# A change to a kernel

A Trainium2 kernel in Tile for eight cores. Each change is traced through the code before it is run; then its result is given, and at the end why.

## The inputs

From the reference program:

~~~python
D_MODEL = 1024
BATCH = 1
SEQ = 256
DEPTH = 2
N_HEADS = 4
HEAD_DIM = 64
V_DIM = 2 * HEAD_DIM
ATTN_QK = N_HEADS * 2 * HEAD_DIM
ATTN_V = N_HEADS * V_DIM
ROPE_THETA = 10000.0
Q_BLOCK = 128
CONV_CH = 512
CONV_K = 31
CONV_PAD = (CONV_K - 1) // 2
IN_SPLITS = (ATTN_QK, 2 * ATTN_QK, 2 * ATTN_QK + ATTN_V,
             2 * ATTN_QK + ATTN_V + 2 * CONV_CH)
IN_COLS = 2 * ATTN_QK + ATTN_V + 2 * CONV_CH + 2 * D_MODEL
D_FF = 2816
N_EXPERTS = 8
TOP_K = 2
D_EXPERT = 3584
N_DENSE = (DEPTH + 1) // 2
N_MOE = DEPTH // 2
PLE_DIM = 256
EPS = 1e-6
kernel_name = "hybrid_diffattn_conformer_moe_encoder"
_drawn_inputs = setup_float32
def setup_float32(seed: int = 0) -> dict:
    key = jax.random.key(0)
    ks = iter(jax.random.split(key, 40))
    def w(shape, fan_in):
        return jax.random.normal(next(ks), shape, jnp.float32) * (fan_in ** -0.5)
    def gain(shape):
        return 1.0 + 0.02 * jax.random.normal(next(ks), shape, jnp.float32)
    def bias(shape, scale=0.02):
        return scale * jax.random.normal(next(ks), shape, jnp.float32)
    return {
        "x": jax.random.normal(next(ks), (BATCH, SEQ, D_MODEL), jnp.float32),
        "p": jax.random.normal(next(ks), (DEPTH, BATCH, SEQ, PLE_DIM), jnp.float32),
        "g_mix": gain((DEPTH, D_MODEL)),
        "w_in": w((DEPTH, D_MODEL, IN_COLS), D_MODEL),
        "lam": 0.1 * jax.random.normal(next(ks), (DEPTH, 4, HEAD_DIM), jnp.float32),
        "g_subln": gain((DEPTH, V_DIM)),
        "w_attn_out": w((DEPTH, ATTN_V, D_MODEL), ATTN_V),
        "conv_w": w((DEPTH, CONV_K, CONV_CH), CONV_K),
        "conv_b": bias((DEPTH, CONV_CH)),
        "conv_ln_g": gain((DEPTH, CONV_CH)),
        "conv_ln_b": bias((DEPTH, CONV_CH)),
        "w_conv_out": w((DEPTH, CONV_CH, D_MODEL), CONV_CH),
        "w_o": w((DEPTH, D_MODEL, D_MODEL), D_MODEL),
        "g_ffn": gain((DEPTH, D_MODEL)),
        "w_ff_gu": w((N_DENSE, D_MODEL, 2 * D_FF), D_MODEL),
        "w_ff_down": w((N_DENSE, D_FF, D_MODEL), D_FF),
        "w_router": w((N_MOE, D_MODEL, N_EXPERTS), D_MODEL),
        "b_router": bias((N_MOE, N_EXPERTS), 0.01),
        "we_gu": w((N_MOE, N_EXPERTS, D_MODEL, 2 * D_EXPERT), D_MODEL),
        "we_down": w((N_MOE, N_EXPERTS, D_EXPERT, D_MODEL), D_EXPERT),
        "g_ple": gain((DEPTH, D_MODEL)),
        "w_ple_gate": w((DEPTH, D_MODEL, D_MODEL), D_MODEL),
        "w_ple_proj": w((DEPTH, PLE_DIM, D_MODEL), PLE_DIM),
        "g_final": gain((D_MODEL,)),
    }
def setup_float32(seed=0):
    import zlib
    import numpy as np
    out = dict(_drawn_inputs(seed))
    spreads = {}
    factors = {'g_subln': 12.343,
     'conv_ln_g': 5.968,
     'conv_ln_b': 13.487,
     'b_router': 39.6,
     'g_ple': 54.07,
     'g_final': 8.339,
     'g_ffn': 4.422}
    for name, (base, spread) in spreads.items():
        noise = np.random.default_rng([zlib.crc32(name.encode()), seed]).standard_normal(out[name].shape)
        drawn = base * np.exp(spread * noise) if base else spread * noise
        out[name] = __import__('jax').numpy.asarray(drawn.astype(out[name].dtype))
    for name, factor in factors.items():
        out[name] = (out[name] * factor).astype(out[name].dtype)
    return out
def setup_inputs():
    return {k: jnp.asarray(v).astype(jnp.bfloat16) for k, v in setup_float32(0).items()}
~~~

## The kernel

This version passes the check below. Parts that the changes do not touch are left out, as marked.

~~~python
import math
import numpy as np
import concourse.bass as bass
from concourse import mybir
F32, F16, BF, I32 = mybir.dt.float32, mybir.dt.float16, mybir.dt.bfloat16, mybir.dt.int32
AF, ALU, AX = mybir.ActivationFunctionType, mybir.AluOpType, mybir.AxisListType
RG = [list(range(8))]
EPS = 1e-6
KB = 1024
def input_shard_spec():
    A = ("core_a", "core_b", "hbm")
    return {
        "p": (None, None, A, None),
        "w_attn_out": (None, None, A),
        "w_conv_out": (None, None, A),
        "w_o": (None, None, A),
# ... lines 17 to 26 stand in the diff
    perm = np.zeros((128, 128), np.float32)
    for d in range(128):
        if d % 64 < 32:
            perm[d + 32, d] = -1.0
        else:
            perm[d - 32, d] = 1.0
    tri = np.triu(np.ones((128, 128), np.float32), 1)
    iota = np.broadcast_to(np.arange(256, dtype=np.float32), (128, 256))
# ... lines 35 to 41 stand in the diff
    out = outs[0]
    c16_np, cs_np = _consts()
    c16_d = nc.inline_tensor(np.ascontiguousarray(c16_np), name="c16_tab")
    cs_d = nc.inline_tensor(np.ascontiguousarray(cs_np), name="cs_tab")
    oh_d = nc.inline_tensor(np.eye(8, dtype=np.float32), name="onehot_tab")
    pid = nc.partition_id()
    head, qb = pid // 2, pid % 2
    from contextlib import ExitStack
    es = ExitStack()
    with es:
        cp = es.enter_context(tc.sbuf_pool(name="cp", bufs=1))
        big = es.enter_context(tc.sbuf_pool(name="big", bufs=1))
        wk = es.enter_context(tc.sbuf_pool(name="wk", bufs=1))
        tp = es.enter_context(tc.sbuf_pool(name="tp", bufs=12))
        pp = es.enter_context(tc.psum_pool(name="pp", bufs=1))
        bank = [0, 8]
        def ps(shape, dt=F32, tag=None):
            if tag is None:
                tag = f"ps{bank[0] % bank[1]}"
                bank[0] += 1
            return pp.tile(shape, dt, name="ps", tag=tag)
        loads = []
        def load(o, i, depth=4):
            ins_ = nc.sync.dma_start(out=o, in_=i)
            if len(loads) >= depth:
                tc.add_manual_dep(
                    ins_.ins,
                    loads[-depth].ins.name,
                    mybir.DependencyInfo(mybir.DependencyClass.Sync, mybir.DependencyReason.DATA),
                    reason="pace",
                )
            loads.append(ins_)
            return ins_
# ... lines 75 to 83 stand in the diff
            t = tp.tile(shape, F32, name="rt", tag="t")
            y = tp.tile(shape, F32, name="ry", tag="t")
            for a, b in ((0.703952253, 0.703952253 * 2.38924456), (0.5, 1.5)):
                V.tensor_tensor(t[:], cur, cur, ALU.mult)
                V.scalar_tensor_tensor(t[:], t[:], -a, s_[:], ALU.mult, ALU.mult)
                V.scalar_tensor_tensor(y[:], t[:], b, cur, ALU.add, ALU.mult)
                cur = y[:]
# ... lines 91 to 127 stand in the diff
                c0 = 0
                for off, c in subs:
# ... lines 130 to 142 stand in the diff
            w["wo"] = t
        def load_ple(i, o):
            t = big.tile([128, 8, 1024], BF, name=f"plg{i}", offset=o)
            v = ins["w_ple_gate"][i].rearrange("(k p) c -> p k c", p=128)
            for k in range(0, 8, 2):
                load(t[:, k : k + 2, :], v[:, k : k + 2, :])
            W[i]["plg"] = t
            t = big.tile([128, 2, 1024], BF, name=f"plp{i}", offset=o + 16 * KB)
# ... lines 151 to 156 stand in the diff
            for k in range(0, 8, 4):
                load(fgu[:, k : k + 4, s, :], fv[:, k : k + 4, bass.ds(pid * 352 + s * 2816, 352)])
        fdn = big.tile([128, 3, 1024], BF, name="fdn", offset=94 * KB)
        dv = ins["w_ff_down"][0]
        load(fdn[:, 0:2, :], dv[0:256, :].rearrange("(k p) c -> p k c", p=128))
        load(fdn[0:96, 2, :], dv[256:352, :])
        E = [dict(gu=[], dn=[]) for _ in range(2)]
        base, dbase = (0, 84 * KB), (56 * KB, 28 * KB)
        def load_gu(e, c):
            t = big.tile([128, 8, 2, 256], BF, name=f"gu{e}_{c}", offset=base[e] + c * 8 * KB)
            v = ins["we_gu"][0, e].rearrange("(k p) c -> p k c", p=128)
            for s in range(2):
                for k in range(0, 8, 4):
                    load(
                        t[:, k : k + 4, s, :],
                        v[:, k : k + 4, bass.ds(qb * 1792 + s * 3584 + c * 256, 256)],
                    )
            E[e]["gu"].append(t)
        def load_dn(e, c):
# ... lines 176 to 201 stand in the diff
        gsub = cp.tile([128, 2], F32, name="gsub")
# ... lines 203 to 214 stand in the diff
        lamp = big.tile([128, 4, 64], F32, name="lamp", offset=75 * KB)
        lv = lamr[:].rearrange("p (a t d) -> p a t d", t=2, d=64)
        V.tensor_tensor(lamp[:], lv[:, :, 0, :], lv[:, :, 1, :], ALU.mult)
# ... lines 218 to 234 stand in the diff
        diag = [make_diag(0), None]
# ... lines 236 to 242 stand in the diff
            V.tensor_copy(pT[:, i], p0[:])
        xT = cp.tile([128, 8, 32], F32, name="xT")
        p0 = ps([128, 8, 32], BF)
# ... lines 246 to 272 stand in the diff
            S.activation(sq[:], xT[:], AF.Square)
            xg = tp.tile([128, 8, 32], F32, name="nxg", tag="t")
            V.tensor_tensor(xg[:], xT[:], g.unsqueeze(2).to_broadcast([128, 8, 32]), ALU.mult)
            p0 = ps([128, 32])
            for k in range(8):
                mm(p0[:], onesb[:, 0, :], sq[:, k, :], k == 0, k == 7)
            r = rstd_from(p0[:], [128, 32])
            for d in dsts:
                V.tensor_tensor(d, xg[:], r[:].unsqueeze(1).to_broadcast([128, 8, 32]), ALU.mult)
        def mixer(i, cc, B, sems):
# ... lines 283 to 354 stand in the diff
            aT = wk.tile([128, 2, 128], F16, name="aT", tag="aT")
# ... lines 356 to 397 stand in the diff
                for k in range(8):
# ... lines 399 to 438 stand in the diff
                mm(p0[:], idf, rr[:, r, :, :], r == 0, r == 7)
            V.tensor_tensor(xT[:].rearrange("p k i -> p (k i)"), xT[:].rearrange("p k i -> p (k i)"), p0[:], ALU.add)
        def ple(i):
            w = W[i]
            pw = tp.tile([128, 8, 32], F32, name="pw", tag="t")
            p0 = ps([128, 8, 32])
            for m in range(8):
                for k in range(2):
                    mm(p0[:, m, :], w["plp"][:, k, m * 128 : m * 128 + 128], pT[:, i, k, :], k == 0, k == 1)
            S.copy(pw[:], p0[:])
            hp = wk.tile([128, 8, 32], F16, name="hp", tag="hp")
            norm_owner(gple(i), [hp[:]])
            p1 = ps([128, 8, 32])
            for m in range(8):
                for k in range(8):
                    mm(p1[:, m, :], w["plg"][:, k, m * 128 : m * 128 + 128], hp[:, k, :], k == 0, k == 7)
            th = tp.tile([128, 256], F32, name="pth", tag="t")
# ... lines 456 to 459 left out
        B0 = mixer_bufs(0)
# ... lines 461 to 465 left out
        with tc.collective(replica_groups=RG, shared_outs=outs_of(B0) + [hf[:], rr0[:], hT[1][:]], sems=8) as cc:
            sm_ = cc.sems
            mixer(0, cc, B0, sm_)
            norm_owner(gffn(0), [hs[:]])
            inc = cc.remote_dma_broadcast_einops(hf[:], hs[:], remote_sem=sm_[5], repeat="R p k i -> S p R k i")
            cc.wait_inc(sm_[5], inc, acquire=[hf[:]])
# ... lines 472 to 483 left out
            for m in range(8):
# ... lines 485 to 487 left out
                dst = part[:, :, m, :]
                src = p0[:].rearrange("p (s i) -> p s i", s=8)
                if m % 2:
                    V.tensor_copy(dst, src)
                else:
                    S.copy(dst, src)
            inc = cc.remote_dma_broadcast_einops(rr0[:], part[:], remote_sem=sm_[6], rearrange="R p S k i -> S p R k i")
            cc.wait_inc(sm_[6], inc, acquire=[rr0[:]])
            fold(rr0)
            ple(0)
            norm_owner(gmix(1), [hs1[:]])
            inc = cc.remote_dma_broadcast_einops(hT[1][:], hs1[:], remote_sem=sm_[7], repeat="R p k i -> S p R k i")
            cc.wait_inc(sm_[7], inc, acquire=[hT[1][:]])
        for c in range(7):
            load_gu(0, c)
        load_mixer(1)
        wr = cp.tile([128, 8, 8], BF, name="wr")
        load(wr[:], ins["w_router"][0].rearrange("(k p) e -> p k e", p=128))
        br = cp.tile([32, 8], BF, name="br")
        load(br[:], ins["b_router"][0].partition_broadcast(32))
        oh = cp.tile([128, 2, 8], F32, name="oh")
        for e in range(2):
            load(oh[:, e, :], oh_d[bass.ds(head * 2 + e, 1), :].rearrange("a e -> (a e)").partition_broadcast(128))
        wrf = cp.tile([128, 8, 8], F32, name="wrf")
        V.tensor_copy(wrf[:], wr[:])
        for c in range(7):
            load_dn(0, c)
        diag[1] = make_diag(1)
        B1 = mixer_bufs(1)
        htk = cp.tile([128, 2, 1024], F16, name="htk")
        LG = cp.tile([128, 2, 8], F32, name="LG")
        hsf = cp.tile([128, 8, 32], F32, name="hsf")
        hs2 = cp.tile([128, 8, 32], F16, name="hs2", tag="hs")
        hto = cp.tile([32, 1024], F16, name="hto", tag="row2k")
        lgo = cp.tile([32, 8], F32, name="lgo")
        with tc.collective(replica_groups=RG, shared_outs=outs_of(B1) + [htk[:], LG[:]], sems=7) as cc:
            sm_ = cc.sems
            mixer(1, cc, B1, sm_)
            norm_owner(gffn(1), [hs2[:], hsf[:]])
            pl = ps([32, 8])
            for k in range(8):
                mm(pl[:], hsf[:, k, :], wrf[:, k, :], k == 0, k == 7)
            V.tensor_tensor(lgo[:], pl[:], br[:], ALU.add)
            inc = cc.remote_dma_broadcast_einops(
                LG[:], lgo[:], remote_sem=sm_[5], repeat="R (a b) f -> S (R a) b f", sizes={"b": 2}
            )
            cc.wait_inc(sm_[5], inc, acquire=[LG[:]])
            p0 = ps([32, 1024], F16)
            for k in range(8):
                nc.tensor.transpose(p0[:, k * 128 : k * 128 + 128], hs2[:, k, :], idf)
            S.copy(hto[:], p0[:])
            inc = cc.remote_dma_broadcast_einops(
                htk[:], hto[:], remote_sem=sm_[6], repeat="R (a b) f -> S (R a) b f", sizes={"b": 2}
            )
            cc.wait_inc(sm_[6], inc, acquire=[htk[:]])
        for c in range(7):
            load_gu(1, c)
        mx8 = wk.tile([128, 2, 8], F32, name="mx8")
        lo = wk.tile([128, 2, 2], F32, name="lo")
# ... lines 547 to 601 left out
        for e in range(2):
            for b in range(2):
                t = wk.tile([128, 256], F16, name=f"sel{e}{b}")
                V.tensor_scalar(t[:], iota, pos[:, b, e : e + 1], msk[:, b, e : e + 1], ALU.is_equal, ALU.mult)
                sel[e][b] = t
                t2 = wk.tile([128, 256], F16, name="selw", tag="selw")
                V.tensor_scalar(t2[:], t[:], wt[:, b, e : e + 1], None, ALU.mult)
                p0 = ps([128, 2, 128], F16)
                for st in range(2):
                    nc.tensor.transpose(p0[:, st, :], t2[:, st * 128 : st * 128 + 128], idf)
                S.copy(swT[e][:, :, b, :], p0[:])
        yacc = [ps([128, 2, 256], tag=f"ps{4 + j}") for j in range(4)]
        bank[1] = 4
        def expert(e, N):
            NS = (N + 127) // 128
            gu, dn = E[e]["gu"], E[e]["dn"]
            xg = cp.tile([128, 8, N], F16, name="xg", tag="hT1")
            for k in range(0, 8, 2):
                p0 = ps([128, 2, N])
                for j in range(2):
# ... lines 622 to 628 stand in the diff
                for s in range(2):
                    for j in range(B):
                        for k in range(8):
                            c = (f + j) % 2 * 128
                            mm(p0[:, s, j, :], gu[(f + j) // 2][:, k, s, c : c + 128], xg[:, k, :], k == 0, k == 7)
                th = tp.tile([128, B, N], F32, name="eth", tag="t")
                S.activation(th[:], p0[:, 0], AF.Tanh, scale=0.5)
                V.scalar_tensor_tensor(th[:], th[:], 1.0, p0[:, 0], ALU.add, ALU.mult)
                V.scalar_tensor_tensor(act[:, f : f + B, :], th[:], 0.5, p0[:, 1], ALU.mult, ALU.mult)
            ysb = wk.tile([128, NS, 1024], F16, name="ysb", tag="ysb")
            rows = [min(128, N - st * 128) for st in range(NS)]
            if N % 128 in (0, 96):
                for st in range(NS):
                    for hh in range(2):
                        p0 = ps([rows[st], 512])
                        for f in range(14):
                            mm(
# ... lines 646 to 696 left out
        bank[1] = 8
# ... lines 698 to 701 left out
        with tc.collective(replica_groups=RG, shared_outs=[rr1[:], og[:]], sems=2) as cc:
            sm_ = cc.sems
            inc = cc.remote_dma_broadcast_einops(rr1[:], part[:], remote_sem=sm_[0], rearrange="R p S k i -> S p R k i")
            cc.wait_inc(sm_[0], inc, acquire=[rr1[:]])
# ... lines 706 to 712 left out
            inc = cc.remote_dma_broadcast_einops(
                og[:], oo[:], remote_sem=sm_[1], repeat="R (a b) f -> S (R a) b f", sizes={"b": 2}
            )
            cc.wait_inc(sm_[1], inc, acquire=[og[:]])
        nc.sync.dma_start(out=out[0].rearrange("(p b) f -> p b f", b=2), in_=og[:])
~~~

## The check

Each version is built for the chip and then run in the instruction-level simulator with its race detector on. The run must end, and the outputs must be finite and agree with the reference within bounds. A version can fail by a data race, a semaphore race, a deadlock, NaN or inf, wrong values, a read of memory that it has not written, or a refusal by the build. The simulator fills memory that was never written with NaN and refuses most reads of bytes that still belong to an earlier tile. Tile gives a tile its slot at its first write; tiles of one tag take their slots in the order in which the code first writes them, while other ready work may be reordered; a deadlock over slots is found when the kernel is built. The race detector takes semaphore waits and drains, with what follows from them, as order. Queue order serves between TensorE's matmuls and transposes, except in the row-tile case below; on another engine it does not order a compute instruction's write after an earlier compute instruction's read, whatever the distance. It also counts as data races, when nothing orders them, two engines on one PSUM bank and 32-partition quadrant, reads included; two matmuls from different row tiles of one tiling mode into one bank and quadrant; and two Pool instructions in which different Q7 cores both read or both write the same 16 partitions, the cores being counted from each operand's start partition. A wait on an engine's compute instruction covers its earlier compute instructions. Most reads of SBUF or PSUM bytes last written under another tensor's name are refused, padding included.

## Change 1, to the kernel above

~~~diff
--- before.py
+++ after.py
@@ -17,10 +17,8 @@
         "w_ff_down": (None, A, None),
         "we_gu": (None, ("core_a", "core_b"), None, None),
         "we_down": (None, ("core_a", "core_b"), "hbm", None),
-        "conv_w": (None, None, A),
-        "conv_b": (None, A),
-        "conv_ln_g": (None, A),
-        "conv_ln_b": (None, A),
+        "conv_w": (None, None, ("core_a", "core_b")),
+        "conv_b": (None, ("core_a", "core_b")),
     }
 def _consts():
     ident = np.eye(128, dtype=np.float32)
@@ -35,7 +33,7 @@
     inv = 10000.0 ** (-np.arange(0, 64, 2, dtype=np.float32) / 64)
     ang = np.arange(256, dtype=np.float32)[None, :] * inv[np.arange(128) % 32][:, None]
     cs = np.concatenate([np.cos(ang), np.sin(ang)], 1)
-    c16 = np.concatenate([ident, perm, tri, iota, cs], 1).astype(np.float16)
+    c16 = np.concatenate([ident, perm, tri, iota], 1).astype(np.float16)
     return c16, cs.astype(np.float16)
 def kernel(tc, ins, outs):
     nc = tc.nc
@@ -75,9 +73,9 @@
         def mm(o, l, r, start=True, stop=True):
             nc.tensor.matmul(o, lhsT=l, rhs=r, start=start, stop=stop)
         V, S, G = nc.vector, nc.scalar, nc.gpsimd
-        def rstd_from(src, shape):
+        def rstd_from(src, shape, eps=EPS):
             s_ = tp.tile(shape, F32, name="rs", tag="t")
-            V.tensor_scalar(s_[:], src, EPS, None, ALU.add)
+            V.tensor_scalar(s_[:], src, eps, None, ALU.add)
             yi = tp.tile(shape, I32, name="ryi", tag="t")
             V.tensor_scalar(yi[:], s_[:].bitcast(I32), -0.5, float(0x5F1FFFF9), ALU.mult, ALU.add)
             cur = yi[:].bitcast(F32)
@@ -91,37 +89,40 @@
             return y
         x = ins["x"][0]
         x_sb = big.tile([128, 2, 1024], BF, name="x_sb", offset=64 * KB)
-        for j in range(2):
-            load(x_sb[:, j, :], x[j * 128 : (j + 1) * 128, :])
-        c16 = cp.tile([128, 1152], F16, name="c16")
-        nc.scalar.dma_start(out=c16[:], in_=c16_d[:, :])
-        vrow = cp.tile([64, 128], BF, name="vrow")
-        V.memset(vrow[:], 0.0)
-        for nm, r0, n in (("g_mix", 0, 16), ("g_ffn", 16, 16), ("g_ple", 32, 16)):
-            nc.scalar.dma_start(out=vrow[r0 : r0 + n, :], in_=ins[nm].rearrange("i (k p) -> (i k) p", p=128))
-        nc.scalar.dma_start(out=vrow[48:56, :], in_=ins["g_final"].rearrange("(k p) -> k p", p=128))
-        nc.scalar.dma_start(out=vrow[56:58, :], in_=ins["g_subln"][:, :])
-        for nm, r0 in (("conv_b", 58), ("conv_ln_g", 60), ("conv_ln_b", 62)):
-            nc.scalar.dma_start(out=vrow[r0 : r0 + 2, 0:64], in_=ins[nm][:, :])
-        cwr = cp.tile([62, 64], BF, name="cwr")
-        nc.scalar.dma_start(out=cwr[:], in_=ins["conv_w"].rearrange("i j c -> (i j) c"))
+        c16 = cp.tile([128, 640], F16, name="c16")
+        vrow = cp.tile([80, 128], BF, name="vrow")
+        load(x_sb[:, 0, :], x[0:128, :])
+        nc.sync.dma_start(out=c16[:, 0:128], in_=c16_d[:, 0:128])
+        load(x_sb[:, 1, :], x[128:256, :])
+        nc.sync.dma_start(out=vrow[0:16, :], in_=ins["g_mix"].rearrange("i (k p) -> (i k) p", p=128))
+        warm = cp.tile([1, 8], F32, name="warm")
+        V.memset(warm[:], 0.0)
+        S.activation(warm[:], warm[:], AF.Tanh)
+        cwr = cp.tile([62, 128], BF, name="cwr")
+        G.dma_start(out=cwr[:], in_=ins["conv_w"].rearrange("i j c -> (i j) c"))
+        cs2 = cp.tile([128, 2, 384], F16, name="cs2")
+        csv = cs_d.rearrange("p (t n) -> p t n", t=2)
+        G.dma_start(out=vrow[16:32, :], in_=ins["g_ffn"].rearrange("i (k p) -> (i k) p", p=128))
+        G.dma_start(out=vrow[32:48, :], in_=ins["g_ple"].rearrange("i (k p) -> (i k) p", p=128))
+        G.dma_start(out=vrow[48:56, :], in_=ins["g_final"].rearrange("(k p) -> k p", p=128))
+        G.dma_start(out=vrow[56:58, :], in_=ins["g_subln"][:, :])
+        G.dma_start(out=vrow[58:60, :], in_=ins["conv_b"][:, :])
+        for nm, r0 in (("conv_ln_g", 60), ("conv_ln_b", 68)):
+            G.dma_start(out=vrow[r0 : r0 + 8, :], in_=ins[nm].rearrange("i (h p) -> (i h) p", p=128))
         lamr = big.tile([128, 512], BF, name="lamr", offset=74 * KB)
-        nc.scalar.dma_start(out=lamr[:], in_=ins["lam"].rearrange("i a d -> (i a d)").partition_broadcast(128))
+        G.dma_start(out=lamr[:], in_=ins["lam"].rearrange("i a d -> (i a d)").partition_broadcast(128))
         xo = cp.tile([32, 1024], BF, name="xo", tag="row2k")
-        load(xo[:], x[bass.ds(pid * 32, 32), :])
-        csq = cp.tile([128, 2, 128], F16, name="csq")
-        load(csq[:], cs_d.rearrange("p (t n) -> p t n", t=2)[:, :, bass.ds(qb * 128, 128)])
         W = [dict(), dict()]
         def load_mixer(i):
             w = W[i]
             win = ins["w_in"][i].rearrange("(k p) c -> p k c", p=128)
             o = 112 * KB
             for nm, n, subs in (
-                ("wu", 128, ((1536 + pid * 64, 64), (2048 + pid * 64, 64))),
+                ("wu", 256, ((2048 + head * 128, 128), (1536 + head * 128, 128))),
                 ("wk", 128, ((512 + head * 128, 128),)),
                 ("wq", 128, ((head * 128, 128),)),
                 ("wv", 128, ((1024 + head * 128, 128),)),
-                ("wg", 256, ((2560 + pid * 128, 128), (3584 + pid * 128, 128))),
+                ("wg", 256, ((3584 + pid * 128, 128), (2560 + pid * 128, 128))),
             ):
                 t = big.tile([128, 8, n], BF, name=f"{nm}{i}", offset=o)
                 o += 16 * n
@@ -130,13 +131,17 @@
                     load(t[:, :, c0 : c0 + c], win[:, :, bass.ds(off, c)])
                     c0 += c
                 w[nm] = t
+                if i == 0 and nm == "wu":
+                    load(cs2[:, :, 128:384], csv)
+                    load(cs2[:, :, 0:128], csv[:, :, bass.ds(qb * 128, 128)])
+                    load(c16[:, 128:640], c16_d[:, 128:640])
             t = big.tile([128, 4, 128], BF, name=f"ao{i}", offset=o)
             o += KB
             load(t[:], ins["w_attn_out"][i].rearrange("(k p) c -> p k c", p=128))
             w["ao"] = t
-            t = big.tile([64, 8, 128], BF, name=f"co{i}", offset=o)
-            o += 2 * KB
-            load(t[:], ins["w_conv_out"][i].rearrange("(k p) c -> p k c", p=64))
+            t = big.tile([128, 4, 128], BF, name=f"co{i}", offset=o)
+            o += KB
+            load(t[:], ins["w_conv_out"][i].rearrange("(k p) c -> p k c", p=128))
             w["co"] = t
             t = big.tile([128, 8, 128], BF, name=f"wo{i}", offset=o)
             load(t[:], ins["w_o"][i].rearrange("(k p) c -> p k c", p=128))
@@ -151,6 +156,7 @@
             load(t[:], ins["w_ple_proj"][i].rearrange("(k p) c -> p k c", p=128))
             W[i]["plp"] = t
         load_mixer(0)
+        load(xo[:], x[bass.ds(pid * 32, 32), :])
         fgu = big.tile([128, 8, 2, 352], BF, name="fgu", offset=100 * KB)
         fv = ins["w_ff_gu"][0].rearrange("(k p) c -> p k c", p=128)
         for s in range(2):
@@ -176,26 +182,51 @@
             t = big.tile([128, 2, 1024], BF, name=f"dn{e}_{c}", offset=dbase[e] + c * 4 * KB)
             load(t[:], ins["we_down"][0, e, c * 256 : (c + 1) * 256, :].rearrange("(k p) c -> p k c", p=128))
             E[e]["dn"].append(t)
+        hT = [
+            big.tile([128, 8, 8, 32], F16, name="hT0", offset=88 * KB),
+            cp.tile([128, 8, 8, 32], F16, name="hT1", tag="hT1"),
+        ]
+        def xprep():
+            for j in range(2):
+                ssq = wk.tile([128, 1], F32, name="ssq", tag=f"ssq{j}")
+                junk = big.tile([128, 1024], F16, name="junk", offset=72 * KB)
+                S.activation(junk[:], x_sb[:, j, :], AF.Square, scale=1.0 / 32, accum_out=ssq[:])
+                rst = rstd_from(ssq[:], [128, 1])
+                dg = big.tile([128, 128], F16, name=f"dg{j}", offset=68 * KB + j * 256)
+                V.tensor_scalar(dg[:], idf, rst[:], None, ALU.mult)
+                for kk in range(2):
+                    p0 = ps([128, 4, 128])
+                    for k in range(4):
+                        c = (kk * 4 + k) * 128
+                        mm(p0[:, k, :], x_sb[:, j, c : c + 128], dg[:])
+                    for k in range(4):
+                        src = p0[:, k, :].rearrange("p (r i) -> p r i", r=4)
+                        dst = hT[0][:, 4 * j : 4 * j + 4, kk * 4 + k, :]
+                        if k % 2:
+                            V.tensor_scalar(dst, src, gmix(0)[:, kk * 4 + k : kk * 4 + k + 1], None, ALU.mult)
+                        else:
+                            S.activation(dst, src, AF.Copy, scale=gmix(0)[:, kk * 4 + k : kk * 4 + k + 1])
         idf = c16[:, 0:128]
         permT = c16[:, 128:256]
         tri = c16[:, 256:384]
         iota = c16[:, 384:640]
-        cosk = c16[:, 640:896]
-        sink = c16[:, 896:1152]
         idb = cp.tile([128, 128], BF, name="idb")
         V.tensor_copy(idb[:], idf)
         onesb = cp.tile([128, 3, 128], BF, name="onesb")
         V.memset(onesb[:, 0, :], 1.0 / 1024)
         V.memset(onesb[:, 1, :], 1.0 / 128)
         V.memset(onesb[:, 2, :], 1.0)
-        onesf = cp.tile([64, 65], F32, name="onesf")
-        V.memset(onesf[:, 0:64], 1.0)
-        V.memset(onesf[:, 64:65], 1.0 / 512)
-        vec = cp.tile([128, 64], F32, name="vec")
-        p0 = ps([128, 64], BF)
-        nc.tensor.transpose(p0[:], vrow[:], idb[0:64, 0:64])
-        V.tensor_copy(vec[:], p0[:])
+        onesf = cp.tile([128, 128], F32, name="onesf")
+        G.memset(onesf[:], 1.0 / 512)
         gmix = lambda i: vec[:, i * 8 : i * 8 + 8]
+        vec = cp.tile([128, 80], F32, name="vec")
+        p0 = ps([128, 16], BF)
+        nc.tensor.transpose(p0[:], vrow[0:16, :], idb[0:16, 0:16])
+        V.tensor_copy(vec[:, 0:16], p0[:])
+        xprep()
+        p0 = ps([128, 80], BF)
+        nc.tensor.transpose(p0[:], vrow[:], idb[0:80, 0:80])
+        V.tensor_copy(vec[:, 16:76], p0[:, 16:76])
         gffn = lambda i: vec[:, 16 + i * 8 : 24 + i * 8]
         gple = lambda i: vec[:, 32 + i * 8 : 40 + i * 8]
         gfin = vec[:, 48:56]
@@ -203,12 +234,12 @@
         lam_init = [0.8 - 0.6 * math.exp(-0.3 * i) for i in range(2)]
         for i in range(2):
             V.tensor_scalar(gsub[:, i : i + 1], vec[:, 56 + i : 57 + i], 1.0 - lam_init[i], None, ALU.mult)
-        lnh = cp.tile([64, 4], F32, name="lnh")
-        V.tensor_scalar(lnh[:], vec[0:64, 60:64], 0.5, None, ALU.mult)
-        cw = cp.tile([64, 62], F32, name="cw")
-        p0 = ps([64, 62], BF)
+        lnh = cp.tile([128, 16], F32, name="lnh")
+        V.tensor_scalar(lnh[:], vec[:, 60:76], 0.5, None, ALU.mult)
+        cw = cp.tile([128, 62], F32, name="cw")
+        p0 = ps([128, 62], BF)
         nc.tensor.transpose(p0[:], cwr[:], idb[0:62, 0:62])
-        V.tensor_copy(cw[:], p0[:])
+        V.tensor_scalar(cw[:], p0[:], 0.5, None, ALU.mult)
         thr = cp.tile([1, 7], F32, name="thr")
         for j in range(7):
             V.memset(thr[:, j : j + 1], 32.0 * (j + 1) + 0.5)
@@ -218,17 +249,17 @@
         lams = cp.tile([128, 4], F32, name="lams")
         V.tensor_reduce(lams[:], lamp[:], AX.X, ALU.add)
         S.activation(lams[:], lams[:], AF.Exp)
-        lamt = cp.tile([128, 2], F32, name="lamt")
+        nlam = cp.tile([128, 2], F32, name="nlam")
         for i in range(2):
             V.scalar_tensor_tensor(
-                lamt[:, i : i + 1], lams[:, 2 * i : 2 * i + 1], lam_init[i], lams[:, 2 * i + 1 : 2 * i + 2], ALU.add, ALU.subtract
+                nlam[:, i : i + 1], lams[:, 2 * i + 1 : 2 * i + 2], -lam_init[i], lams[:, 2 * i : 2 * i + 1], ALU.add, ALU.subtract
             )
         def make_diag(i):
-            diag = cp.tile([64, 32, 64], BF, name="diag", tag="diag")
+            diag = cp.tile([128, 32, 128], BF, name="diag", tag="diag")
             G.tensor_tensor(
                 diag[:, 0:31, :],
-                idb[0:64, 0:64].unsqueeze(1).to_broadcast([64, 31, 64]),
-                cw[:, i * 31 : i * 31 + 31].unsqueeze(2).to_broadcast([64, 31, 64]),
+                idb[:].unsqueeze(1).to_broadcast([128, 31, 128]),
+                cw[:, i * 31 : i * 31 + 31].unsqueeze(2).to_broadcast([128, 31, 128]),
                 ALU.mult,
             )
             return diag
@@ -236,7 +267,7 @@
         pT = cp.tile([128, 2, 2, 32], BF, name="pT")
         for i in range(2):
             pr = wk.tile([32, 256], BF, name="pr", tag=f"pr{i}")
-            nc.scalar.dma_start(out=pr[:], in_=ins["p"][i, 0])
+            G.dma_start(out=pr[:], in_=ins["p"][i, 0])
             p0 = ps([128, 2, 32], BF)
             for k in range(2):
                 nc.tensor.transpose(p0[:, k, :], pr[:, k * 128 : k * 128 + 128], idb[0:32, 0:32])
@@ -246,27 +277,6 @@
         for k in range(8):
             nc.tensor.transpose(p0[:, k, :], xo[:, k * 128 : k * 128 + 128], idb[0:32, 0:32])
         V.tensor_copy(xT[:], p0[:])
-        hT = [
-            big.tile([128, 8, 8, 32], F16, name="hT0", offset=88 * KB),
-            cp.tile([128, 8, 8, 32], F16, name="hT1", tag="hT1"),
-        ]
-        for j in range(2):
-            ssq = wk.tile([128, 1], F32, name="ssq", tag=f"ssq{j}")
-            junk = big.tile([128, 1024], F16, name="junk", offset=72 * KB)
-            S.activation(junk[:], x_sb[:, j, :], AF.Square, scale=1.0 / 32, accum_out=ssq[:])
-            rst = rstd_from(ssq[:], [128, 1])
-            xn = big.tile([128, 1024], F16, name=f"xn{j}", offset=(68 + 2 * j) * KB)
-            V.tensor_scalar(xn[:], x_sb[:, j, :], rst[:], None, ALU.mult)
-            p0 = ps([128, 8, 128], F16)
-            for k in range(8):
-                nc.tensor.transpose(p0[:, k, :], xn[:, k * 128 : k * 128 + 128], idf)
-            for k in range(8):
-                src = p0[:, k, :].rearrange("p (r i) -> p r i", r=4)
-                dst = hT[0][:, 4 * j : 4 * j + 4, k, :]
-                if k % 2:
-                    V.tensor_scalar(dst, src, gmix(0)[:, k : k + 1], None, ALU.mult)
-                else:
-                    S.activation(dst, src, AF.Copy, scale=gmix(0)[:, k : k + 1])
         load_ple(0, 64 * KB)
         def norm_owner(g, dsts):
             sq = tp.tile([128, 8, 32], BF, name="nsq", tag="t")
@@ -283,72 +293,75 @@
             w = W[i]
             h = hT[i]
             hk = lambda k: h[:, :, k, :]
-            pa, pg = ps([64, 256]), ps([64, 256])
+            pg, pa = ps([128, 160]), ps([128, 160])
+            for t, c in ((pg, 0), (pa, 128)):
+                for k in range(8):
+                    mm(t[:], w["wu"][:, k, c : c + 128], h[:, bass.ds(qb * 3, 5), k, :], k == 0, k == 7)
+            zp = wk.tile([128, 208], F16, name="zp", tag="zp")
+            V.memset(zp[:], 0.0)
+            sg = tp.tile([128, 160], F32, name="sg", tag="t")
+            S.activation(sg[:], pg[:], AF.Tanh, scale=0.5)
+            V.scalar_tensor_tensor(zp[:, bass.ds(47 - qb * 32, 160)], sg[:], 1.0, pa[:], ALU.add, ALU.mult)
+            pqk = ps([128, 384])
             for k in range(8):
-                mm(pg[:], w["wu"][:, k, 64:128], hk(k), k == 0, k == 7)
+                mm(pqk[:, 128:384], w["wk"][:, k, :], hk(k), k == 0, k == 7)
             for k in range(8):
-                mm(pa[:], w["wu"][:, k, 0:64], hk(k), k == 0, k == 7)
-            sg = tp.tile([64, 256], F32, name="sg", tag="t")
-            S.activation(sg[:], pg[:], AF.Tanh, scale=0.5)
-            V.tensor_scalar(sg[:], sg[:], 0.5, 0.5, ALU.mult, ALU.add)
-            zp = wk.tile([64, 288], F16, name="zp", tag="zp")
-            V.memset(zp[:, 0:15], 0.0)
-            V.memset(zp[:, 271:288], 0.0)
-            V.tensor_tensor(zp[:, 15:271], sg[:], pa[:], ALU.mult)
-            pk, pq = ps([128, 256]), ps([128, 256])
-            for k in range(8):
-                mm(pk[:], w["wk"][:, k, :], hk(k), k == 0, k == 7)
-            for k in range(8):
-                mm(pq[:], w["wq"][:, k, :], hk(k), k == 0, k == 7)
-            k_sb = wk.tile([128, 256], F16, name="k_sb", tag="k_sb")
-            S.copy(k_sb[:], pk[:])
-            q_sb = wk.tile([128, 128], F16, name="q_sb", tag="q_sb")
-            S.copy(q_sb[:], pq[:, bass.ds(qb * 128, 128)])
-            prk, prq = ps([128, 256]), ps([128, 128])
-            mm(prk[:], permT, k_sb[:])
-            mm(prq[:], permT, q_sb[:])
-            rot = {}
-            for nm, src, pr_, c_, s_, n in (
-                ("q", q_sb, prq, csq[:, 0, :], csq[:, 1, :], 128),
-                ("k", k_sb, prk, cosk, sink, 256),
-            ):
-                t1 = tp.tile([128, n], F32, name="t1", tag="t")
-                t2 = tp.tile([128, n], F32, name="t2", tag="t")
-                r_ = wk.tile([128, n], F16, name="r_", tag="r_" + nm)
-                G.tensor_tensor(t1[:], src[:], c_, ALU.mult)
-                V.tensor_tensor(t2[:], pr_[:], s_, ALU.mult)
-                V.tensor_tensor(r_[:], t1[:], t2[:], ALU.add)
-                rot[nm] = r_
+                mm(pqk[:, 0:128], w["wq"][:, k, :], h[:, bass.ds(qb * 4, 4), k, :], k == 0, k == 7)
+            qk = big.tile([128, 384], F16, name=f"qk{i}", offset=146432)
+            S.copy(qk[:], pqk[:])
+            prt = ps([128, 384])
+            mm(prt[:], permT, qk[:])
+            t1 = big.tile([128, 384], F32, name=f"t1{i}", offset=143360)
+            t2 = big.tile([128, 384], F32, name=f"t2{i}", offset=144896)
+            qkr = big.tile([128, 384], F16, name=f"qkr{i}", offset=147200)
+            V.tensor_tensor(t1[:], qk[:], cs2[:, 0, :], ALU.mult)
+            V.tensor_tensor(t2[:], prt[:], cs2[:, 1, :], ALU.mult)
+            V.tensor_tensor(qkr[:], t1[:], t2[:], ALU.add)
             pvt = ps([128, 256])
             for k in range(8):
                 mm(pvt[:], w["wv"][:, k, :], hk(k), k == 0, k == 7)
-            vt = wk.tile([128, 256], F16, name="vt", tag="vt")
+            vt = big.tile([128, 256], F16, name=f"vt{i}", offset=150016)
             S.copy(vt[:], pvt[:])
+            pc = ps([128, 128])
+            for j in range(31):
+                mm(pc[:], diag[i][:, j, :], zp[:, 32 + j : 160 + j], j == 0, j == 30)
+            S.activation(
+                B["cv"][:],
+                pc[:].rearrange("p (s i) -> p s i", s=4).unsqueeze(1).to_broadcast([128, 2, 4, 32]),
+                AF.Identity,
+                bias=vec[:, 58 + i : 59 + i],
+            )
+            inc = cc.remote_dma_broadcast_einops(
+                B["cvr"][:].rearrange("p h q i -> p (h q) i"),
+                B["cv"][:].rearrange("p q s i -> p (q s i)"),
+                remote_sem=sems[0],
+                rearrange="R p (S i) -> S p R i",
+            )
+            cc.wait_inc(sems[0], inc, acquire=[B["cvr"][:]])
+            psc = ps([128, 2, 256])
+            for c in range(2):
+                mm(psc[:, c, :], qkr[64 * c : 64 * c + 64, 0:128], qkr[64 * c : 64 * c + 64, 128:384])
+            mx = wk.tile([128, 2], F32, name="mx", tag="mx")
+            V.tensor_reduce(mx[:], psc[:], AX.X, ALU.max)
+            V.tensor_scalar(mx[:], mx[:], -0.125, None, ALU.mult)
+            pe = big.tile([128, 2, 256], F16, name=f"pe{i}", offset=148992)
+            sm = wk.tile([128, 2], F32, name="sm", tag="sm")
+            for c in range(2):
+                S.activation(
+                    pe[:, c, :], psc[:, c, :], AF.Exp, bias=mx[:, c : c + 1], scale=0.125, accum_out=sm[:, c : c + 1]
+                )
+            rc = wk.tile([128, 1], F32, name="rc", tag="rc")
+            V.reciprocal(rc[:], sm[:, 1:2])
+            V.scalar_tensor_tensor(rc[:], rc[:], nlam[:, i : i + 1], sm[:, 0:1], ALU.mult, ALU.mult)
+            a = wk.tile([128, 256], F16, name="a", tag="a")
+            V.scalar_tensor_tensor(a[:], pe[:, 1, :], rc[:], pe[:, 0, :], ALU.mult, ALU.add)
+            es_ = wk.tile([128, 1], F32, name="es", tag="es")
+            V.scalar_tensor_tensor(es_[:], sm[:, 0:1], EPS, sm[:, 0:1], ALU.mult, ALU.mult)
             pv = ps([128, 2, 128], F16)
             for j in range(2):
                 nc.tensor.transpose(pv[:, j, :], vt[:, j * 128 : j * 128 + 128], idf)
             v_sb = wk.tile([128, 2, 128], F16, name="v_sb", tag="v_sb")
             S.copy(v_sb[:], pv[:])
-            pr = []
-            rs_ = []
-            for c in range(2):
-                psc = ps([128, 256])
-                mm(psc[:], rot["q"][64 * c : 64 * c + 64, :], rot["k"][64 * c : 64 * c + 64, :])
-                mx = wk.tile([128, 1], F32, name="mx", tag=f"mx{c}")
-                V.tensor_reduce(mx[:], psc[:], AX.X, ALU.max)
-                V.tensor_scalar(mx[:], mx[:], -0.125, None, ALU.mult)
-                pe = wk.tile([128, 256], F16, name="pe", tag=f"pe{c}")
-                sm = wk.tile([128, 1], F32, name="sm", tag=f"sm{c}")
-                S.activation(pe[:], psc[:], AF.Exp, bias=mx[:], scale=0.125, accum_out=sm[:])
-                rc = wk.tile([128, 1], F32, name="rc", tag=f"rc{c}")
-                V.reciprocal(rc[:], sm[:])
-                pr.append(pe)
-                rs_.append(rc)
-            V.tensor_tensor(rs_[1][:], rs_[1][:], lamt[:, i : i + 1], ALU.mult)
-            t1 = tp.tile([128, 256], F32, name="pt1", tag="t")
-            V.tensor_scalar(t1[:], pr[1][:], rs_[1][:], None, ALU.mult)
-            a = wk.tile([128, 256], F16, name="a", tag="a")
-            V.scalar_tensor_tensor(a[:], pr[0][:], rs_[0][:], t1[:], ALU.mult, ALU.subtract)
             pat = ps([128, 2, 128], F16)
             for j in range(2):
                 nc.tensor.transpose(pat[:, j, :], a[:, j * 128 : j * 128 + 128], idf)
@@ -356,42 +369,41 @@
             V.tensor_copy(aT[:], pat[:])
             po = ps([128, 128])
             for j in range(2):
-                mm(po[:], v_sb[:, j, :], aT[:, j, :], j == 0, j == 1)
+                mm(po[:], aT[:, j, :], v_sb[:, j, :], j == 0, j == 1)
             osq = tp.tile([128, 128], BF, name="osq", tag="t")
-            S.activation(osq[:], po[:], AF.Square)
-            pss = ps([128, 128])
-            mm(pss[:], onesb[:, 1, :], osq[:])
-            ro = rstd_from(pss[:], [128, 128])
-            V.scalar_tensor_tensor(B["o"][:], po[:], gsub[:, i : i + 1], ro[:], ALU.mult, ALU.mult)
-            pc = ps([64, 256])
-            for j in range(31):
-                mm(pc[:], diag[i][:, j, :], zp[:, j : j + 256], j == 0, j == 30)
-            c2 = wk.tile([64, 2, 256], F32, name="c2", tag="c2")
-            S.activation(c2[:, 0, :], pc[:], AF.Identity, bias=vec[0:64, 58 + i : 59 + i])
-            G.tensor_tensor(c2[:, 1, :], c2[:, 0, :], c2[:, 0, :], ALU.mult)
-            pst = ps([1, 512])
-            mm(pst[:], onesf[:, 64:65], c2[:].rearrange("p a b -> p (a b)"))
-            S.copy(B["st"][:], pst[:])
-            inc = cc.remote_dma_broadcast_einops(B["str"][:], B["st"][:], remote_sem=sems[0], repeat="R p f -> S (R p) f")
-            cc.wait_inc(sems[0], inc, acquire=[B["str"][:]])
-            pmv = ps([64, 512])
-            mm(pmv[:], onesf[0:8, 0:64], B["str"][:])
-            mu = tp.tile([64, 256], F32, name="mu", tag="t")
-            S.copy(mu[:], pmv[:, 0:256])
-            vr = tp.tile([64, 256], F32, name="vr", tag="t")
+            oss = wk.tile([128, 1], F32, name="oss", tag="oss")
+            S.activation(osq[:], po[:], AF.Square, scale=128.0**-0.5, accum_out=oss[:])
+            ro = rstd_from(oss[:], [128, 1], es_[:])
+            on = wk.tile([128, 128], F16, name="on", tag="on")
+            V.tensor_scalar(on[:], po[:], ro[:], None, ALU.mult)
+            pot = ps([128, 128], F16)
+            nc.tensor.transpose(pot[:], on[:], idf)
+            V.tensor_scalar(B["o"][:], pot[:], gsub[:, i : i + 1], None, ALU.mult)
+            c2 = big.tile([128, 4, 2, 32], F32, name=f"c2{i}", offset=147968)
+            S.copy(c2[:, :, 0, :], B["cvr"][:, :, bass.ds(pid // 4, 1), :].rearrange("p h q i -> p h (q i)"))
+            V.tensor_tensor(c2[:, :, 1, :], c2[:, :, 0, :], c2[:, :, 0, :], ALU.mult)
+            pst = ps([128, 2, 32])
+            for hd in range(4):
+                mm(pst[:].rearrange("p a i -> p (a i)"), onesf[:], c2[:, hd].rearrange("p a i -> p (a i)"), hd == 0, hd == 3)
+            mu = tp.tile([128, 32], F32, name="mu", tag="t")
+            S.copy(mu[:], pst[:, 0, :])
+            vr = tp.tile([128, 32], F32, name="vr", tag="t")
             V.tensor_tensor(vr[:], mu[:], mu[:], ALU.mult)
-            V.tensor_tensor(vr[:], pmv[:, 256:512], vr[:], ALU.subtract)
-            vr = rstd_from(vr[:], [64, 256])
-            cn = tp.tile([64, 256], F32, name="cn", tag="t")
-            V.tensor_tensor(cn[:], c2[:, 0, :], mu[:], ALU.subtract)
-            V.tensor_tensor(cn[:], cn[:], vr[:], ALU.mult)
-            V.tensor_scalar(cn[:], cn[:], lnh[:, i : i + 1], lnh[:, 2 + i : 3 + i], ALU.mult, ALU.add)
-            S.activation(vr[:], cn[:], AF.Tanh)
-            V.scalar_tensor_tensor(B["z"][:], vr[:], 1.0, cn[:], ALU.add, ALU.mult)
-            inc = cc.remote_dma_broadcast_einops(B["zr"][:], B["z"][:], remote_sem=sems[1], repeat="R p f -> S p R f")
-            cc.wait_inc(sems[1], inc, acquire=[B["zr"][:]])
+            V.tensor_tensor(vr[:], pst[:, 1, :], vr[:], ALU.subtract)
+            rl = rstd_from(vr[:], [128, 32])
+            cn = wk.tile([128, 4, 32], F32, name="cn", tag="cn")
+            bc = lambda t: t.unsqueeze(1).to_broadcast([128, 4, 32])
+            V.tensor_tensor(cn[:], c2[:, :, 0, :], bc(mu[:]), ALU.subtract)
+            V.tensor_tensor(cn[:], cn[:], bc(rl[:]), ALU.mult)
+            V.tensor_tensor(cn[:], cn[:], lnh[:, i * 4 : i * 4 + 4].unsqueeze(2).to_broadcast([128, 4, 32]), ALU.mult)
+            V.tensor_tensor(cn[:], cn[:], lnh[:, 8 + i * 4 : 12 + i * 4].unsqueeze(2).to_broadcast([128, 4, 32]), ALU.add)
+            ct = wk.tile([128, 4, 32], F32, name="ct", tag="ct")
+            S.activation(ct[:], cn[:], AF.Tanh)
+            V.scalar_tensor_tensor(B["z"][:], ct[:], 1.0, cn[:], ALU.add, ALU.mult)
             inc = cc.remote_dma_broadcast_einops(B["or"][:], B["o"][:], remote_sem=sems[2], repeat="R p f -> S p R f")
             cc.wait_inc(sems[2], inc, acquire=[B["or"][:]])
+            inc = cc.remote_dma_broadcast_einops(B["zr"][:], B["z"][:], remote_sem=sems[1], repeat="R p k i -> S p R k i")
+            cc.wait_inc(sems[1], inc, acquire=[B["zr"][:]])
             sgt = []
             for s in range(2):
                 pgt = ps([128, 256])
@@ -399,40 +411,39 @@
                     mm(pgt[:], w["wg"][:, k, s * 128 : s * 128 + 128], hk(k), k == 0, k == 7)
                 t = tp.tile([128, 256], F32, name="sgt", tag="t")
                 S.activation(t[:], pgt[:], AF.Tanh, scale=0.5)
-                V.tensor_scalar(t[:], t[:], 0.5, 0.5, ALU.mult, ALU.add)
                 sgt.append(t)
             pcd, pad = ps([128, 256]), ps([128, 256])
-            for r in range(8):
-                mm(pcd[:], w["co"][:, r, :], B["zr"][:, r, :], r == 0, r == 7)
             for hd in range(4):
                 mm(pad[:], w["ao"][:, hd, :], B["or"][:, 2 * hd : 2 * hd + 2, :], hd == 0, hd == 3)
-            V.tensor_tensor(sgt[1][:], sgt[1][:], pcd[:], ALU.mult)
-            V.tensor_tensor(sgt[0][:], sgt[0][:], pad[:], ALU.mult)
+            for hd in range(4):
+                mm(pcd[:], w["co"][:, hd, :], B["zr"][:, :, hd, :], hd == 0, hd == 3)
+            V.scalar_tensor_tensor(sgt[1][:], sgt[1][:], 1.0, pad[:], ALU.add, ALU.mult)
+            V.scalar_tensor_tensor(sgt[0][:], sgt[0][:], 1.0, pcd[:], ALU.add, ALU.mult)
             V.tensor_tensor(B["y"][:], sgt[0][:], sgt[1][:], ALU.add)
             inc = cc.remote_dma_broadcast_einops(B["yr"][:], B["y"][:], remote_sem=sems[3], repeat="R p f -> S p R f")
             cc.wait_inc(sems[3], inc, acquire=[B["yr"][:]])
             pd = ps([128, 256])
             for k in range(8):
                 mm(pd[:], w["wo"][:, k, :], B["yr"][:, k, :], k == 0, k == 7)
-            S.copy(B["d"][:], pd[:])
+            S.activation(B["d"][:], pd[:], AF.Copy, scale=0.5)
             inc = cc.remote_dma_broadcast_einops(B["dr"][:], B["d"][:], remote_sem=sems[4], rearrange="R p (S i) -> S p R i")
             cc.wait_inc(sems[4], inc, acquire=[B["dr"][:]])
             V.tensor_tensor(xT[:], xT[:], B["dr"][:], ALU.add)
         def mixer_bufs(i):
             B = {}
-            B["or"] = big.tile([128, 8, 128], F16, name=f"or{i}", offset=129 * KB)
-            B["zr"] = big.tile([64, 8, 256], F16, name=f"zr{i}", offset=131 * KB)
-            B["yr"] = big.tile([128, 8, 256], F16, name=f"yr{i}", offset=135 * KB)
-            B["str"] = cp.tile([8, 512], F32, name=f"str{i}", tag="Bstr")
+            B["or"] = big.tile([128, 8, 128], F16, name=f"or{i}", offset=130 * KB)
+            B["zr"] = big.tile([128, 8, 4, 32], F16, name=f"zr{i}", offset=132 * KB)
+            B["yr"] = big.tile([128, 8, 256], F16, name=f"yr{i}", offset=134 * KB)
+            B["cvr"] = cp.tile([128, 4, 2, 32], F16, name=f"cvr{i}", tag="Bcvr")
             B["dr"] = cp.tile([128, 8, 32], F16, name=f"dr{i}", tag="Bdr")
-            B["st"] = cp.tile([1, 512], F32, name=f"st{i}", tag="row2k")
-            B["z"] = cp.tile([64, 256], F16, name=f"z{i}", tag="Bz")
+            B["cv"] = cp.tile([128, 2, 4, 32], F16, name=f"cv{i}", tag="Bcv")
+            B["z"] = cp.tile([128, 4, 32], F16, name=f"z{i}", tag="Bz")
             B["o"] = cp.tile([128, 128], F16, name=f"o{i}", tag="Bo")
             B["y"] = cp.tile([128, 256], F16, name=f"y{i}", tag="By")
             B["d"] = cp.tile([128, 256], F16, name=f"d{i}", tag="Bd")
             return B
         def outs_of(B):
-            return [B[k][:] for k in ("or", "zr", "yr", "str", "dr")]
+            return [B[k][:] for k in ("or", "zr", "yr", "cvr", "dr")]
         def fold(rr):
             p0 = ps([128, 256])
             for r in range(8):
@@ -622,7 +633,7 @@
                     for b in range(2):
                         mm(p0[:, j, :], htk[:, b, (k + j) * 128 : (k + j) * 128 + 128], sel[e][b][:, 0:N], b == 0, b == 1)
                 (S.copy if k % 4 else V.tensor_copy)(xg[:, k : k + 2, :], p0[:])
-            act = wk.tile([128, 14, N], F16, name="eact", tag="eact")
+            act = big.tile([128, 14, N], F16, name=f"eact{e}_{N}", offset=140 * KB)
             B = 2 if N <= 128 else 1
             for f in range(0, 14, B):
                 p0 = ps([128, 2, B, N])
~~~

### Trace

1. Hunks in order.
 - Shard spec: `conv_w`/`conv_b` split four ways, `conv_ln_*` whole.
 - `c16` cut to 640 columns; `rstd_from` gains `eps`.
 - Loads: `vrow` becomes [80,128], its memset goes, DMAs move to Sync/Pool, `cs2` is new.
 - `load_mixer`: `wu` 256 wide, `co` [128,4,128].
 - `xprep`: scaled diagonals `dg`, matmuls from `x_sb`.
 - Setup: `vec` [128,80] filled in two parts, `onesf`, `lnh`, `cw`, `nlam`, wider `diag`.
 - Mixer: conv on 160 columns, joint `qk`, `cv`/`cvr` exchange, joint `psc`, per-row norm, gates with factors of 2 moved.
 - `mixer_bufs`: new shapes and offsets. Expert: `eact` moves to `big` at 140 KB.

2. Shards. `head = pid // 2` matches a split over core_a, core_b, as `oh_d[bass.ds(head * 2 + e, 1), :]` does for the experts. `conv_w` gives 62 rows of 128, matching `cwr` [62,128].

3. `vrow`. The DMAs cover rows 0:16, 16:32, 32:48, 48:56, 56:58, 58:60, then 60:68 and 68:76. Does anything write 76:80? No printed line does, now that `V.memset(vrow[:], 0.0)` is gone. `nc.tensor.transpose(p0[:], vrow[:], idb[0:80, 0:80])` reads all 80 rows. The NaN rows become output columns 76:80, and `V.tensor_copy(vec[:, 16:76], p0[:, 16:76])` leaves those out. A pure move would confine the NaN; an arithmetic product would spread it through 0 times NaN. The Trainium skill calls this a matmul with a transpose mode on and does not say what NaN does there. This stays a real suspicion of a never-written read.

4. `xprep`. It is called after `idf`, `gmix` and `vec[:, 0:16]` exist. `dg0` and `dg1` sit at 68 KB and 68 KB+256, `junk` at 72–74 KB, `x_sb` at 64–68 KB: all disjoint. Each `p0` is 4·128·4 = 2048 bytes, one bank. Four starting matmuls use full K=128 and disjoint columns, and no accumulation is left open to lose its bits. Output is channel by token, scaled by the token's rstd: the same value as before.

5. Conv window. For `qb`=0, blocks 0..4 land at `zp` 47..206; tap j, column t reads index 32+j+t, which is position t+j−15. For `qb`=1, blocks 3..7 start at position 96, index 15; the same index is position 128+t+j−15. The highest index read is 189, below 208. The padding is zero from the memset. `(tanh+1)*pa` is twice the gated value, and `cw` carries 0.5. Values agree.

6. `big` offsets. In `load_mixer`, 112 KB + 16·896 bytes = 126 KB, then `ao` to 127, `co` to 128, `wo` to 130. `or` 130–132, `zr` 132–134, `yr` 134–138. Then `t1` 143360–144896, `t2` to 146432, `qk` to 147200, `qkr` to 147968, `c2` to 148992, `pe` to 150016, `vt` to 150528. All lie without overlap. `gu1` ends at 84+56 = 140 KB, and `eact` at N=256 takes 7168 bytes, ending at 150528 too.

7. Space. `big` grows 7168 while `wk` loses the same for `eact`. In `cp`, `diag` adds 4096, `cs2` 1536 and `Bcv` 512, against `c16` −1024, `csq` −512 and `Bstr` to `Bcvr` −1536; the net is near +3.3 KiB. `wk` loses about 4 KiB more (`c2`, `pe`, `k_sb`, `vt` against `cn`, `ct`, `on`). The sum does not grow.

8. Exchange of conv results. `cv` is p,(q s i), so destination S = 4q+s gets block s from each R = 2h+qb. The reader takes `bass.ds(pid // 4, 1)`, its own half. Statistics over four heads use 1/512 and 64 columns. `zr` comes back as R,k,i and `co` indexes k: consistent. `cc.wait_inc(sems[0], inc, acquire=[B["cvr"][:]])` precedes the read; each exchange has its own semaphore, with indices 0 to 4 distinct.

9. Scores. Before, each c had its own tile: `psc = ps([128, 256])` inside the loop, so the two matmuls went to successive banks. Now `psc = ps([128, 2, 256])` is 2·256·4 = 2048 bytes, one whole bank. Then `mm(psc[:, c, :], qkr[64 * c : 64 * c + 64, 0:128], qkr[64 * c : 64 * c + 64, 128:384])`.
 - c=0: K partitions 0–63, row tile at row 0, output columns 0:256, partitions 0–127.
 - c=1: K partitions 64–127, row tile at row 64, columns 256:512, partitions 0–127.
 Both have K=64 and M=128, hence the same tiling mode, and all four quadrants of one bank are shared. Does any wait stand between them? The loop body is only the `mm`; `V.tensor_reduce(mx[:], psc[:], AX.X, ALU.max)` comes after both. Two TensorE instructions get queue order only, which the check excludes across row tiles. The Trainium skill's PSUM page says different row tiles may not access one bank at the same time, and that software must keep them apart. Disjoint columns do not help, since the rule is per bank and quadrant. This is a conflict on every schedule, in both mixers.

10. Attention after scores. `a = pe0 − lam·(sm0/sm1)·pe1`, which is `sm0` times the old value; `es_ = EPS·sm0²` scales the epsilon accordingly, and `nlam` has the negative sign. `po` is now query by value, so its row sum of squares with scale 128^-0.5 is the mean. `pot` transposes it back for `gsub`. Values agree.

11. Gates. `wg` order is now (3584, 2560), so `sgt[0]` pairs with conv and `sgt[1]` with attention, as the new products use them. The removed halves return through `scale=0.5` on `B["d"]`. This closes.

12. Other row-tile uses. `pst`, `pqk`, `pc` and `prt` all use 128 partitions of K, so only `psc` mixes row tiles in one bank.

13. Weighing. Space, offsets, conv indexing, exchanges and algebra close. Two faults remain: unwritten `vrow` rows 76:80, whose columns are dropped and whose effect depends on how the transpose treats NaN; and two row tiles in one `psc` bank, which is named outright as a data race and holds on every schedule. The second ranks higher. The forecast is a PSUM race at the scores, with the unwritten rows as the main alternative.

Verdict before the run: it fails with a data race (chance of passing: 7 in 100).

### Result

The version failed with a data race.

~~~text
concourse.bass_interp.WorkerRaceCondition: Worker process crashed during simulation: 1 (exit code 1), 2 (exit code 1), 3 (exit code 1), 4 (exit code 1), 5 (exit code 1), 6 (exit code 1), 7 (exit code 1), 8 (exit code 1)
Worker 1 raised bass_rust.PsumBankConflict: PSUM bank conflict (core 0): PE WRITE(ps_428) and the earlier PE WRITE(ps_428) both use PSUM bank 0, partitions 0-31, and nothing orders them: the earlier instruction is PE instruction #208 and engine PE is only synchronized with PE instructions through #148. PSUM collision: two Tensor Engine matmuls from different row tiles (stationary operands at SBUF partitions 0 and 64, tiling mode 64x128) write the same PSUM bank quadrant (partitions 0-127 and 0-127) without ordering. The PE array runs different row tiles of one tiling mode concurrently; on trn2 [cut]
Prior Instruction I-429 :  PE Matmult wait:S[DVE_88]>=56 out=[dt.float32@ps_428_set:[[512, 128], [1, 256]]] in=[dt.float16@qkr0_378_set+128:[[384, 64], [1, 256]], dt.float16@qkr0_378_set:[[384, 64], [1, 128]]] start_tensor_calc=True stop_tensor_calc=True tile_size=(64, 128) tile_position=(0, 0) ldweights=False  layer=timed_kernel
Current Instruction I-430 :  PE Matmult out=[dt.float32@ps_428_set+256:[[512, 128], [1, 256]]] in=[dt.float16@qkr0_378_set+24704:[[384, 64], [1, 256]], dt.float16@qkr0_378_set+24576:[[384, 64], [1, 128]]] start_tensor_calc=True stop_tensor_calc=True tile_size=(64, 128) tile_position=(64, 0) ldweights=False  update:S[PE_88]+=2 layer=timed_kernel
Prior Instruction Traceback:
File "kernel.py", line 479, in kernel
mixer(0, cc, B0, sm_)
File "kernel.py", line 343, in mixer
mm(psc[:, c, :], qkr[64 * c : 64 * c + 64, 0:128], qkr[64 * c : 64 * c + 64, 128:384])
File "kernel.py", line 74, in mm
nc.tensor.matmul(o, lhsT=l, rhs=r, start=start, st
~~~

## Trying a fix

Step 9 found this: ps_428 is psc in mixer(0), and I-429 and I-430 are its c=0 and c=1 matmuls at tile_position (0, 0) and (64, 0), both in PSUM bank 0. Each row tile needs its own PSUM tile, as before; the joint qkr, mx, sm and pe can stay.

~~~diff
--- before.py
+++ after.py
@@ -339,9 +339,10 @@
             )
             cc.wait_inc(sems[0], inc, acquire=[B["cvr"][:]])
-            psc = ps([128, 2, 256])
+            psc = [ps([128, 256]), ps([128, 256])]
             for c in range(2):
-                mm(psc[:, c, :], qkr[64 * c : 64 * c + 64, 0:128], qkr[64 * c : 64 * c + 64, 128:384])
+                mm(psc[c][:], qkr[64 * c : 64 * c + 64, 0:128], qkr[64 * c : 64 * c + 64, 128:384])
             mx = wk.tile([128, 2], F32, name="mx", tag="mx")
-            V.tensor_reduce(mx[:], psc[:], AX.X, ALU.max)
+            for c in range(2):
+                V.tensor_reduce(mx[:, c : c + 1], psc[c][:], AX.X, ALU.max)
             V.tensor_scalar(mx[:], mx[:], -0.125, None, ALU.mult)
             pe = big.tile([128, 2, 256], F16, name=f"pe{i}", offset=148992)
@@ -349,5 +350,5 @@
             for c in range(2):
                 S.activation(
-                    pe[:, c, :], psc[:, c, :], AF.Exp, bias=mx[:, c : c + 1], scale=0.125, accum_out=sm[:, c : c + 1]
+                    pe[:, c, :], psc[c][:], AF.Exp, bias=mx[:, c : c + 1], scale=0.125, accum_out=sm[:, c : c + 1]
                 )
             rc = wk.tile([128, 1], F32, name="rc", tag="rc")
~~~

The two score tiles take successive tags of the eight, so both are live in different banks and no bank holds two row tiles. The rotation moves on by one slot, first written in code order, and no SBUF byte is added. The unwritten rows 76:80 of vrow went through the transpose before PE reached the scores without a refusal; NaN that spread from them, or a later fault in the exchanges, is the remaining risk. Chance of passing: 80 in 100.

The patched version gave wrong values.

~~~text
AssertionError: relative error 2.274788e-02 > 2e-2
assert 0.022747880495922253 < 0.02
~~~

### A second try, on top of the first

The first try's cause was right: the bank conflict is gone and a fault it hid now shows. The error is 2.27e-2 against 2e-2, and the indices and signs recount as correct, so rounding is the likely cause, perhaps through a router near-tie. Old code multiplied x_sb by the F32 rst and rounded each product; dg rounds rst itself to F16, so one error scales a token's whole hT[0] row. B["cv"] and B["cvr"] round the conv output to F16 before the layer norm, where c2 was F32 throughout, in both mixers. This repair supplies both values near F32: a second diagonal with the remainder of rst, and F32 exchange buffers. B["cv"] moves to 143360, over t1, whose last use precedes it, so cp does not grow.

~~~diff
--- before.py
+++ after.py
@@ -195,9 +195,12 @@
                 dg = big.tile([128, 128], F16, name=f"dg{j}", offset=68 * KB + j * 256)
                 V.tensor_scalar(dg[:], idf, rst[:], None, ALU.mult)
+                dl = big.tile([128, 128], F16, name=f"dl{j}", offset=69 * KB + j * 256)
+                V.scalar_tensor_tensor(dl[:], idf, rst[:], dg[:], ALU.mult, ALU.subtract)
                 for kk in range(2):
                     p0 = ps([128, 4, 128])
                     for k in range(4):
                         c = (kk * 4 + k) * 128
-                        mm(p0[:, k, :], x_sb[:, j, c : c + 128], dg[:])
+                        mm(p0[:, k, :], x_sb[:, j, c : c + 128], dg[:], True, False)
+                        mm(p0[:, k, :], x_sb[:, j, c : c + 128], dl[:], False, True)
                     for k in range(4):
                         src = p0[:, k, :].rearrange("p (r i) -> p r i", r=4)
@@ -436,7 +439,7 @@
             B["zr"] = big.tile([128, 8, 4, 32], F16, name=f"zr{i}", offset=132 * KB)
             B["yr"] = big.tile([128, 8, 256], F16, name=f"yr{i}", offset=134 * KB)
-            B["cvr"] = cp.tile([128, 4, 2, 32], F16, name=f"cvr{i}", tag="Bcvr")
+            B["cvr"] = cp.tile([128, 4, 2, 32], F32, name=f"cvr{i}", tag="Bcvr")
             B["dr"] = cp.tile([128, 8, 32], F16, name=f"dr{i}", tag="Bdr")
-            B["cv"] = cp.tile([128, 2, 4, 32], F16, name=f"cv{i}", tag="Bcv")
+            B["cv"] = big.tile([128, 2, 4, 32], F32, name=f"cv{i}", offset=143360)
             B["z"] = cp.tile([128, 4, 32], F16, name=f"z{i}", tag="Bz")
             B["o"] = cp.tile([128, 128], F16, name=f"o{i}", tag="Bo")
~~~

The two diagonals sum to rst almost exactly, and each pair of matmuls closes its group before the next start in the bank. Bcvr grows by 512 bytes and Bcv frees 512. dl0 and dl1 lie at 69 KB, between dg and junk. The same token could still pick another expert, since the extra F16 rounding in on remains, and the cause rests on elimination and not on a printed value, so the odds are about even. Chance of passing: 50 in 100.

The patched version passed the check.

The check passed with both patches, so the race and the excess error are gone. It does not show whether the finer diagonal, the F32 exchange or both were needed, nor that a router near-tie was involved; it was not run on a chip. The race is cured. Given up are the joint reduce, one matmul per block in `xprep` and an exchange of half the bytes. The extra F16 rounding of `on` is another new one, and it remains.

## Why change 1 failed

The race rests on the stated check and the Trainium skill's PSUM page: matmuls from different row tiles of one tiling mode must not write one bank and quadrant without a wait or an explicit drain between them. Before the change, each c took its own `psc = ps([128, 256])`, hence its own bank. A chip would be harmed too: the page measured such writes raising error 1004 at four or more fp32 columns per matmul, and these write 256.

The second fault was numerical: algebra that closes still has to keep its precision. A rounded scale gives every product made with it the same relative error, where rounding each product gives separate ones; and a value exchanged in F16 enters the following layer norm already rounded. Before the change, `rst` stayed F32 until `xn`, and the conv output stayed F32 through the statistics. Supplying the conv output in F32 and `rst` nearly so, as two F16 diagonals, brought the error within its bound.

The trace in hindsight. Step 9 decided the first failure. Step 12's conclusion is true, but its list is short: it leaves out, among others, `nc.tensor.transpose(p0[:], vrow[0:16, :], idb[0:16, 0:16])` and the 80-row, 62-row and 32-row transposes, which have fewer partitions of K; every one starts at partition 0, so none brings a second row tile into its bank. Step 3's doubt is settled for this check: the patched version leaves `vrow` rows 76:80 unwritten and passes, so their read was not refused and no NaN reached the outputs. Steps 4, 8 and 10 hold as algebra, but the trace weighed no rounding: "the same value as before" in step 4 passes over `dg` in F16, step 8 over `cv` and `cvr` in F16, and step 10 over `on` in F16, so step 13 counted no numerical fault.

To carry over. When two matmuls whose stationary operands start at different partitions (here 0 and 64) are merged into one PSUM tile, check whether both write one bank and 32-partition quadrant and whether a wait or an explicit drain stands between the writes; disjoint columns do not separate row tiles. When algebra is moved, check also the dtype in which each scale and each exchanged value is now stored, since equal formulas can round differently.
